# A change to a kernel

A Trainium2 kernel in raw Bass for eight cores. Each change is traced through the code before it is run; then its result is given, and at the end why.

## The inputs

From the reference program:

~~~python
D_MODEL = 1024
BATCH = 16
SEQ = 2048
DEPTH = 2
DEC_BATCH = 32
DEC_SEQ = 64
PAST_LEN = 4096
CHUNK = 64
GMLP_CHUNK = 128
GMLP_GROUPS = 4
GMLP_WIDTH = D_MODEL
GMLP_GROUP_DIM = GMLP_WIDTH // GMLP_GROUPS
HGRN_EXPAND = 128
HGRN_HEADS = D_MODEL // HGRN_EXPAND
HGRN_DK = HGRN_EXPAND
HGRN_DV = D_MODEL // HGRN_HEADS
HGRN_QK_WIDTH = HGRN_HEADS * HGRN_DK
HGRN_WIDTH = HGRN_HEADS * HGRN_DV
HGRN_BLOCK = 16
N_BRANCH = 2
IN_SIZES = (GMLP_WIDTH, GMLP_WIDTH, GMLP_WIDTH, HGRN_QK_WIDTH, HGRN_QK_WIDTH, HGRN_WIDTH, HGRN_WIDTH, D_MODEL, D_MODEL)
IN_COLS = sum(IN_SIZES)
EPS = 1e-6
kernel_name = "gmlp_hgrn2_gated_streaming_step"
def setup_inputs(seed: int = 0) -> dict:
    key = jax.random.key(seed)
    ks = jax.random.split(key, 24)
    nrm = jax.random.normal
    D = D_MODEL
    return {
        "x_prompt": nrm(ks[0], (BATCH, SEQ, D), jnp.float32),
        "x_sample": nrm(ks[1], (DEC_BATCH, DEC_SEQ, D), jnp.float32),
        "state_hgrn": 0.5 * nrm(ks[2], (DEPTH, DEC_BATCH, HGRN_HEADS, HGRN_DK, HGRN_DV), jnp.float32),
        "c_prompt": nrm(ks[3], (BATCH, D), jnp.float32),
        "c_sample": nrm(ks[4], (DEC_BATCH, D), jnp.float32),
        "w_ada": 0.5 * D ** -0.5 * nrm(ks[5], (DEPTH, D, 3 * D), jnp.float32),
        "b_ada": 0.01 * nrm(ks[6], (DEPTH, 3 * D), jnp.float32),
        "norm_g": 1.0 + 0.05 * nrm(ks[7], (DEPTH, D), jnp.float32),
        "w_in": D ** -0.5 * nrm(ks[8], (DEPTH, D, IN_COLS), jnp.float32),
        "ln_v_g": 1.0 + 0.05 * nrm(ks[9], (DEPTH, GMLP_WIDTH), jnp.float32),
        "ln_v_b": 0.01 * nrm(ks[10], (DEPTH, GMLP_WIDTH), jnp.float32),
        "w_s": 0.5 * GMLP_CHUNK ** -0.5 * nrm(ks[11], (DEPTH, GMLP_GROUPS, GMLP_CHUNK, GMLP_CHUNK), jnp.float32),
        "b_s": 1.0 + 0.1 * nrm(ks[12], (DEPTH, GMLP_GROUPS, GMLP_CHUNK), jnp.float32),
        "lb_raw": nrm(ks[13], (DEPTH, HGRN_QK_WIDTH), jnp.float32),
        "gnorm_g": 1.0 + 0.05 * nrm(ks[14], (DEPTH, HGRN_WIDTH), jnp.float32),
        "w_pa": GMLP_WIDTH ** -0.5 * nrm(ks[15], (DEPTH, GMLP_WIDTH, D), jnp.float32),
        "w_pb": HGRN_WIDTH ** -0.5 * nrm(ks[16], (DEPTH, HGRN_WIDTH, D), jnp.float32),
        "w_o": D ** -0.5 * nrm(ks[17], (DEPTH, D, D), jnp.float32),
        "final_g": 1.0 + 0.05 * nrm(ks[18], (D,), jnp.float32),
    }
~~~

## The kernel

This version passes the check below. Parts that the changes do not touch are left out, as marked.

~~~python
import numpy as np
import ml_dtypes
from contextlib import ExitStack
import concourse.bass as bass
import concourse.mybir as mybir
from concourse.bass_utils import run_bass_kernel_spmd
F32 = mybir.dt.float32
BF16 = mybir.dt.bfloat16
U32 = mybir.dt.uint32
AF = mybir.ActivationFunctionType
ALU = mybir.AluOpType
EPS = 1e-6
D = 1024
NT = 9
NPT = 8
NW = 3
NBLK = 30
B_Q, B_ZB, B_F, B_I, B_V, B_U, B_ZA, B_MRG, B_O, B_ADA = 0, 2, 4, 6, 8, 10, 12, 14, 22, 24
class Tick:
    def __init__(self, sem, p, s=None, first=2 * NPT, step=1):
        self.sem, self.p, self.s, self.first, self.step = sem, p, p if s is None else s, first, step
    def at(self, rnd, k):
        return self.step * (min(rnd, self.first) * self.p + max(0, rnd - self.first) * self.s + k)
# ... lines 24 to 28 left out
UNITS = unit_list()
UNIT_OF = {tl: u for u, tl in enumerate(UNITS)}
NU = len(UNITS)
def shape_of(t):
    if t < NPT:
        return dict(p=True, T=512, NB=4, seq=t // 4, first=t % 4 == 0, last=t % 4 == 3, segs=[(0, 512, t // 4)])
    return dict(p=False, T=256, NB=2, seq=None, first=True, last=True, segs=[(i * 64, i * 64 + 64, 2 + i) for i in range(4)])
def weight_order():
    out = []
# ... lines 38 to 50 stand in the diff
    dram_out = lambda name, shape, dt=F32: nc.dram_tensor(name, list(shape), dt, kind="ExternalOutput").ap()
    xp_d = dram_in("xp", [NPT, 128, 8, 512])
    xs_d = dram_in("xs", [128, 8, 256])
    cT = dram_in("cT", [128, 8, 6])
    s0 = dram_in("s0", [2, 4, 128, 8, 128])
    wall = dram_in("wall", [2, NBLK, 128, 8 * 512])
# ... lines 57 to 64 stand in the diff
    yp_d = dram_out("yp", [NPT, 128, 8, 512])
    ys_d = dram_out("ys", [128, 8, 256])
# ... lines 67 to 69 left out
    wsc = nc.dram_tensor("wsc", [2, NBLK, 128, 8 * 512], BF16).ap()
    bspd = nc.dram_tensor("bspd", [4, 128, D], F32).ap()
    with ExitStack() as es:
        def sb(name, shape, dt=F32):
            return es.enter_context(nc.sbuf_tensor("sb_" + name, list(shape), dt))
        def sem(name):
            return es.enter_context(nc.semaphore(name))
        xT = [sb(f"x{i}", [128, 8, 512]) for i in range(2)]
        hT = [sb(f"h{i}", [128, 8, 512], BF16) for i in range(2)]
        wb = [sb(f"wb{i}", [128, 8, 512], BF16) for i in range(NW)]
        S = sb("S", [128, 2, 8, 128]); Zb = sb("Zb", [128, 2, 8, 128], BF16)
        vtok = sb("vtok", [128, 4, 1024], BF16); itok = sb("itok", [128, 4, 1024], BF16)
        kdT = sb("kdT", [128, 4, 1024], BF16); szb = sb("szb", [128, 4, 1024], BF16)
        gu = sb("gu", [128, 8, 512], BF16); ktl = sb("ktl", [128, 8, 512], BF16)
        qx = sb("qx", [128, 8, 4, 192], BF16); kd = sb("kd", [128, 4, 512], BF16)
        fr = sb("fr", [128, 8, 512])
        ATs = sb("ATs", [128, 2, 4, 128], BF16); sq = sb("sq", [128, 2, 512])
        xn = sb("xn", [128, 2, 512]); xa = sb("xa", [128, 3, 512]); rT = sb("rT", [128, 512])
        WTs = sb("WTs", [128, 4, 512], BF16); Bsp = sb("Bsp", [128, 8, 128])
# ... lines 89 to 91 left out
        pv = sb("pv", [128, 2, 64]); fg = sb("fg", [128, 8]); mod = sb("mod", [128, 2, 24, 6])
        cTs = sb("cTs", [128, 8, 6]); scb = sb("scb", [128, 8, 6], BF16)
        lbv = sb("lbv", [128, 8]); lnoml = sb("lnoml", [128, 8]); bk = sb("bk", [128, 2, 8])
        st6 = sb("st6", [128, 4, 2, 2, 3]); mv = sb("mv", [128, 4, 2]); rsv = sb("rsv", [128, 4])
        ss = sb("ss", [128, 8, 4]); rg = sb("rg", [128, 8, 4]); mhalf = sb("mhalf", [128, 4])
        pbank = [es.enter_context(nc.psum_tensor(f"pb{i}", [128, 512], F32)) for i in range(8)]
# ... lines 98 to 103 stand in the diff
        bcb = itok[:, 2:4, :].rearrange("p a b -> p (a b)").bitcast(F32)
# ... lines 105 to 121 left out
        full = sem("psum_full")
        t_q = tick("silu_q", 16, 8); t_zb = tick("silu_zb", 8, 4); t_e = tick("exp_f", 8); t_L = tick("ln_f", 8)
# ... lines 124 to 132 left out
        t_fy = tick("x_final", 8, first=NT); t_mod = tick("mod", 0); t_dc = tick("dve_const", 0); t_su = tick("setup", 0)
        t_lf = tick("log_f", 8, first=NPT); t_arg = tick("k_arg", 8); t_df = tick("frame_diffs", 4); t_kd = tick("kd", 8, 16)
# ... lines 135 to 154 stand in the diff
            held = set()
            freed = [None] * 8
            st = dict(clock=0, full=0, w=-1)
            def bank(tag, tick_, value, hold=False):
                i = min((j for j in range(8) if j not in held), key=lambda j: stamp[j])
                st["clock"] += 1
                stamp[i] = st["clock"]
                if hold:
                    held.add(i)
                if freed[i] is not None:
                    e.wait_ge(freed[i][0].sem, freed[i][1])
                freed[i] = (tick_, value)
                where[tag] = i
                return pbank[i]
            def unhold(tag):
                held.discard(where[tag])
                st["clock"] += 1
                stamp[where[tag]] = st["clock"]
            def closes(tag, ins):
                st["full"] += 1
                nfull[tag] = st["full"]
                ins.then_inc(full, 1)
# ... lines 177 to 183 stand in the diff
            def mod_mm(pm, col, src):
                for j in range(4):
                    for kc in range(8):
                        ins = e.matmul(pm[:, col + j * 6:col + j * 6 + 6], lhsT=src[:, kc, j * 128:(j + 1) * 128], rhs=scb[:, kc, :], start=kc == 0, stop=kc == 7)
                return ins
# ... lines 189 to 202 left out
            for u, (t, l) in enumerate(UNITS):
                q = shape_of(t)
                T, NB = q["T"], q["NB"]
# ... lines 206 to 209 left out
                def fm_group(tag, w_, j, src, tick_, value, hold=False, chunks=False):
                    p_ = bank(tag, tick_, value, hold)
                    for kc in range(8):
                        if chunks:
                            e.wait_ge(t_h.sem, t_h.at(u, (kc + 1) * ns))
                        ins = e.matmul(p_[:, :T], lhsT=w_[:, kc, j * 128:(j + 1) * 128], rhs=src[:, kc, :T], start=kc == 0, stop=kc == 7)
                    closes(tag, ins)
                def tok_group(tag, w_, tb, tick_, value):
                    p_ = bank(tag, tick_, value)
# ... lines 219 to 235 stand in the diff
                        w, w_ = weights()
# ... lines 237 to 261 stand in the diff
                for h in range(8):
                    if h % 4 == 0:
                        w, w_ = weights()
# ... lines 265 to 271 stand in the diff
                        k = half * NB + tb
# ... lines 273 to 278 stand in the diff
                    for tb in range(4):
                        ins = e.transpose(pt[:, tb * 128:(tb + 1) * 128], kd[:, h % 4, tb * 128:(tb + 1) * 128], identb[:])
                    closes(("kt", u, h), ins)
# ... lines 282 to 314 left out
                def outputs(k):
# ... lines 316 to 319 left out
                    for i in range(4):
# ... lines 321 to 323 left out
                        if q["p"]:
                            ins = e.matmul(o_, lhsT=qx[:, h, b, 0:128], rhs=Zb[:, b % 2, h, :], start=False, stop=True)
                        else:
                            e.matmul(po[0:64, i * 128:(i + 1) * 128], lhsT=qx[:, h, b, 0:64], rhs=Zb[:, 0, h, :], start=False, stop=True)
                            ins = e.matmul(po[64:128, i * 128:(i + 1) * 128], lhsT=qx[:, h, b, 64:128], rhs=Zb[:, 1, h, :], start=False, stop=True, tile_position=(0, 64))
                    closes(("o", u, k), ins)
                def yT(h):
                    pt = bank(("yT", u, h), t_yT, t_yT.at(u, h + 1))[:, :].bitcast(BF16)
                    e.wait_ge(t_yb.sem, t_yb.at(u, 4 * (2 * (NB - 1) + h // 4) + 4))
# ... lines 333 to 340 stand in the diff
                        if d == 0:
# ... lines 342 to 346 left out
                    else:
# ... lines 348 to 352 left out
                        else:
# ... lines 354 to 356 left out
                            p_ = bank(("sp", u, fc), t_s, t_s.at(u, fc + 1))
                            for tb in range(NB):
                                ins = e.matmul(p_[:, tb * 128:(tb + 1) * 128], lhsT=vtok[:, tb, fc * 128:(fc + 1) * 128],
                                               rhs=WTs[:, 2 * var + l, (fc // 2) * 128:(fc // 2 + 1) * 128], start=True, stop=True)
# ... lines 361 to 366 stand in the diff
                    if d >= 4 and d % 2 == 0 and (d - 4) // 2 <= NS:
# ... lines 368 to 397 left out
                for dcc in range(8):
                    if dcc % 4 == 0:
                        w, w_ = weights()
# ... lines 401 to 405 left out
                if u + 1 < NU and UNITS[u + 1][0] == t:
# ... lines 407 to 413 stand in the diff
            def rstd(tag, tk, rnd, T):
                e.activation(out=rT[:, :T], in_=pbank[where[tag]][:, :T], func=AF.Ln, scale=1.0, bias=EPS)._wait_ge(full, nfull[tag]).then_inc(tk.sem, 1)
# ... lines 416 to 438 left out
            for u, (t, l) in enumerate(UNITS):
                q = shape_of(t)
                T, NB = q["T"], q["NB"]
# ... lines 442 to 449 left out
                for k in range(2 * NB):
                    half, tb = k // NB, k % NB
                    e.activation(out=szb[:, tb, half * 512:(half + 1) * 512], in_=pbank[where[("zb", u, k)]][:, :], func=AF.Silu)._wait_ge(full, nfull[("zb", u, k)]).then_inc(t_zb.sem, 1)
                if u and UNITS[u - 1][1] == 1:
# ... lines 454 to 460 stand in the diff
                        e.wait_ge(t_rel.sem, t_rel.at(u, s - 1))
                        e.activation(out=ktl[:, s - 2, :T], in_=W(r)[:, :T], func=AF.Exp, scale=1.0, bias=lnoml[:, s - 2:s - 1] if l else 0.0)._wait_ge(t_arg.sem, t_arg.at(u, s - 1)).then_inc(t_ek.sem, 1)
# ... lines 463 to 497 left out
                for d in range(ND):
                    if d < 2 * NB:
                        tb, half = d // 2, d % 2
                        if tb >= 2:
                            e.wait_ge(t_vn.sem, t_vn.at(u, tb - 1))
                        elif not q["p"] and l == 1:
                            e.wait_ge(d_vo, 32)
# ... lines 505 to 510 stand in the diff
                        if fc >= 2:
                            e.wait_ge(t_ya.sem, t_ya.at(u, fc - 1))
                        e.activation(out=E(fc % 2)[:, :T], in_=pbank[where[("za", u, fc)]][:, :T], func=AF.Silu)._wait_ge(full, nfull[("za", u, fc)]).then_inc(t_z.sem, 1)
# ... lines 514 to 523 left out
                for dc in range(8):
                    for j in range(2):
# ... lines 526 to 528 left out
                        elif dc == 0 and j == 0:
                            e.wait_ge(t_vn.sem, t_vn.at(u, NB if q["p"] else 4))
# ... lines 531 to 537 stand in the diff
                elif u + 1 < NU:
                    norm_rstd(u + 1)
                    for c in range(8):
                        h_chunk(u + 1, c)
# ... lines 542 to 555 stand in the diff
                e.tensor_tensor(out=mod[:, l, n0:n1, :], in0=pbank[where[tag]][:, 0:n * 6].rearrange("p (a b) -> p a b", b=6),
                                in1=pv[:, l, n0:n1].unsqueeze(2).to_broadcast([128, n, 6]), op=ALU.add).then_inc(t_mod.sem, 1)
            def mod_scale(l, seen):
                e.scalar_tensor_tensor(out=mod[:, l, 8:16, :], in0=mod[:, l, 8:16, :], scalar=1.0,
# ... lines 560 to 565 stand in the diff
                e.wait_ge(t_rn.sem, t_rn.at(u, 2))
# ... lines 567 to 571 left out
            def final(t):
                T = shape_of(t)["T"]
# ... lines 574 to 580 left out
            for u, (t, l) in enumerate(UNITS):
                q = shape_of(t)
                T, NB, segs = q["T"], q["NB"], q["segs"]
                NS, ns = 2 * NB, len(segs)
# ... lines 585 to 610 stand in the diff
                    if s < 8:
                        if s >= 2:
                            e.wait_ge(t_ek.sem, t_ek.at(u, s - 1))
                        e.tensor_tensor(out=W(r)[:, :T], in0=pbank[where[("f", u, s)]][:, :T], in1=L(r)[:, :T], op=ALU.add)._wait_ge(t_L.sem, t_L.at(u, s + 1)).then_inc(t_w.sem, 1)
# ... lines 615 to 622 left out
                    if s < 8:
# ... lines 624 to 630 left out
                        e.tensor_tensor(out=halves(C(r)[:, :T]), in0=halves(C(r)[:, :T]), in1=dd[:, s, :NB, 0:4:2].unsqueeze(3).to_broadcast([128, NB, 2, 64]), op=ALU.subtract)._wait_ge(t_ext.sem, t_ext.at(u, s + 1)).then_inc(t_rel.sem, 1)
                    if s >= 6:
                        k = 2 * (s - 6) + 1
                        if k < 2 * NB:
# ... lines 635 to 644 stand in the diff
                    late = 128 if q["p"] else 64
                    wide = lambda p0, p1, c0, c1: maskA[p0:p1, c0:c1].unsqueeze(1).to_broadcast([p1 - p0, 2, c1 - c0])
                    for pair in range(2):
                        e.copy_predicated(out=at[pair][:, :, 32:late], mask=wide(0, 128, 0, late - 32), data=pa[pair][:, :, 0:late - 32])._wait_ge(full, nfull[("A", u, k, pair)]).then_inc(t_at.sem, 1)
# ... lines 649 to 673 left out
                for d in range(ND):
                    if 1 <= d <= 2 * NB:
# ... lines 676 to 681 stand in the diff
                        e.wait_ge(t_lv.sem, t_lv.at(u, 2 * tb + 2))
                        if q["p"]:
                            e.tensor_scalar(out=vtok[:, tb, :], in0=gvt[tb % 2], scalar1=mv[:, tb, 0:1], scalar2=rsv[:, tb:tb + 1], op0=ALU.subtract, op1=ALU.mult).then_inc(t_vn.sem, 1)
# ... lines 685 to 699 left out
                    if d >= 2 * NB + 8:
                        fc = d - 2 * NB - 8
                        if fc == 0:
                            e.wait_ge(d_bs.sem, d_bs.at(u, 1))
                        if fc >= 2:
                            e.wait_ge(t_ya.sem, t_ya.at(u, fc - 1))
                        e.scalar_tensor_tensor(out=blocks(C(fc % 2)[:, :T]), in0=blocks(pbank[where[("sp", u, fc)]][:, :T]), scalar=pv[:, l, 40 + fc:41 + fc],
# ... lines 707 to 714 stand in the diff
                        if k == 1:
# ... lines 716 to 721 left out
                split = u + 1 < NU and UNITS[u + 1][0] != t
                if split:
                    normed(u + 1)
# ... lines 725 to 731 stand in the diff
                        e.scalar_tensor_tensor(out=x_[:, dcc, c0:c1], in0=pbank[where[("wo", u, dcc)]][:, c0:c1], scalar=mod[:, l, 16 + dcc, sq_:sq_ + 1],
                                               in1=x_[:, dcc, c0:c1], op0=ALU.mult, op1=ALU.add).then_inc(t_xu.sem, 1)
                if u + 1 < NU and not split:
# ... lines 735 to 749 stand in the diff
                        e.wait_ge(tk.sem, tk.at(rnd, 2 * (c - 2)))
                    e.tensor_tensor(out=xa[:, 0 if c == 0 else 1 + c % 2, :T], in0=x_[:, c, :T], in1=x_[:, c, :T], op=ALU.mult).then_inc(tk.sem, 1)
                    if c:
                        e.tensor_tensor(out=xa[:, 0, :T], in0=xa[:, 0, :T], in1=xa[:, 1 + c % 2, :T], op=ALU.add)._wait_ge(tk.sem, tk.at(rnd, 2 * c)).then_inc(tk.sem, 1)
            def norm_sums(u):
                t, l = UNITS[u]
                if u:
                    e.wait_ge(full, nfull[("norm", u - 1)])
# ... lines 758 to 765 stand in the diff
                sums(xT[t % 2], shape_of(t)["T"], t_ns, u)
            def final_sums(t):
                u1 = UNIT_OF[(t, 1)]
# ... lines 769 to 778 stand in the diff
                T, NB = q["T"], q["NB"]
# ... lines 780 to 784 left out
                if not q["p"] and l == 0:
# ... lines 786 to 798 stand in the diff
                    if q["p"]:
                        e.tensor_tensor(out=dd[:, hs, :NB, 4:6], in0=dd[:, hs, :NB, 3:4].to_broadcast([128, 4, NB, 2]), in1=dd[:, hs, :NB, 0:4:2], op=ALU.subtract).then_inc(t_df.sem, 1)
# ... lines 801 to 816 left out
                for s in range(8):
# ... lines 818 to 823 left out
                        diffs(0)
# ... lines 825 to 837 stand in the diff
                            crossed(2 + d)
                    if d >= 2 and d % 2 == 0 and (d - 2) // 2 < NB:
                        tb = (d - 2) // 2
                        e.tensor_scalar(out=rsv[:, tb:tb + 1], in0=mv[:, tb, 1:2], scalar1=EPS, scalar2=None, op0=ALU.add)._wait_ge(t_bn.sem, t_bn.at(u, 3 * tb + 3)).then_inc(t_lv.sem, 1)
                        e.tensor_tensor(out=rsv[:, tb:tb + 1], in0=rsv[:, tb:tb + 1], in1=mhalf[:, 0:1], op=ALU.pow)._wait_ge(t_lv.sem, t_lv.at(u, 2 * tb + 1)).then_inc(t_lv.sem, 1)
                    if d >= 6 and d % 2 == 0 and (d - 6) // 2 < NS:
# ... lines 844 to 878 stand in the diff
                fin = UNITS[u - 1][0] if u and UNITS[u - 1][1] == 1 else None
                for i in range(24):
# ... lines 881 to 891 stand in the diff
                    if i == 4 and not q["p"]:
                        e.wait_ge(full, nfull[("wo", u - 1, 7)])
# ... lines 894 to 915 left out
                    if not q["p"] and i == 18:
# ... lines 917 to 919 left out
                        e.dma_start(out=ss_out[l, 2], in_=ktl[:, :, 256:512].bitcast(F32)).then_inc(d_so, 16)
                        e.dma_start(out=ss_out[l, 3], in_=szb[:, 2:4, :].rearrange("p a b -> p (a b)").bitcast(F32).rearrange("p (h v) -> p h v", h=8)).then_inc(d_so, 16)
# ... lines 922 to 928 stand in the diff
            e.wait_ge(d_y[1], 16 * 4)
# ... lines 930 to 942 left out
    c, full, none = (s_ <= t_)[:32, :32].astype(np.float32), np.ones((32, 32)), np.zeros((32, 32))
    maskf = np.block([[full, full, full, none, c], [c, full, full, none, none],
                      [none, none, none, full, c], [none, none, none, c, none]])
    return dict(identb=identb, tril=(s_ <= t_).astype(np.float32), maskf=np.ascontiguousarray(maskf, dtype=np.float32))
def host_weights(w_ada, b_ada, norm_g, w_in, ln_v_g, ln_v_b, w_s, b_s, lb_raw, gnorm_g, w_pa, w_pb, w_o, final_g):
# ... lines 948 to 955 left out
    wall = np.ascontiguousarray(cols.reshape(2, 8, 128, NBLK, 512).transpose(0, 3, 2, 1, 4)).reshape(2, NBLK, 128, 8 * 512)
    fm = lambda v: np.ascontiguousarray(f(v).reshape(-1, 128).T)
    pv = np.empty((128, 2, 64), np.float32)
# ... lines 959 to 962 left out
    bct = np.empty((2, 2, 128, D), np.float32)
# ... lines 964 to 966 left out
    wst = np.zeros((2, 2, 128, 4, 128), np.float32)
    wst[0] = np.transpose(w_s, (0, 3, 1, 2))
    blk = np.transpose(w_s[:, :, 0:64, 0:64], (0, 3, 1, 2))
    wst[1, :, 0:64, :, 0:64] = blk
    wst[1, :, 64:128, :, 64:128] = blk
# ... lines 972 to 978 stand in the diff
    return y.transpose(2, 1, 0).reshape(y.shape[2], D)
def core_inputs(core, x_prompt, x_sample, state_hgrn, c_prompt, c_sample, shared):
    xp = np.asarray(x_prompt[2 * core:2 * core + 2], np.float32).reshape(NPT, 512, D)
# ... lines 982 to 1006 left out
~~~

## The check

Each version is built for the chip and then run in the instruction-level simulator with its race detector on. The run must end, and the outputs must be finite and agree with the reference within bounds. A version can fail by a data race, a semaphore race, a deadlock, NaN or inf, wrong values, a read of memory that it has not written, or a refusal by the build. The simulator fills memory that was never written with NaN and refuses most reads of bytes that still belong to an earlier tile.

## Change 1, to the kernel above

~~~diff
--- before.py
+++ after.py
@@ -38,13 +38,14 @@
     for u, (t, l) in enumerate(UNITS):
         for i in range(24):
             out.append((l, i))
-            if u == 1 and i < 6:
-                out.append((1, B_ADA + i))
+            if u == 1 and i in ADA_AFTER:
+                out.append((1, B_ADA + ADA_AFTER.index(i)))
     return out
-def cast_groups(l):
-    if l == 0:
-        return [(0, 1), (1, 1)] + [(b, 2) for b in range(2, 24, 2)]
-    return [(b, 2) for b in range(B_ADA, 30, 2)] + [(b, 2) for b in range(0, 24, 2)]
+ADA_AFTER = [1, 3, 5, 7, 11, 13]
+def is_cast(u, b):
+    return b >= B_ADA or u in (0, 2) or (u in (1, 3) and b % 2 == 1)
+def is_kept(u, b):
+    return b < B_ADA and ((u in (0, 2) and b % 2 == 0) or (u in (1, 3) and b % 2 == 1))
 def build_nc():
     nc = bass.Bass("TRN2", target_bir_lowering=False)
     dram_in = lambda name, shape, dt=F32: nc.dram_tensor(name, list(shape), dt, kind="ExternalInput").ap()
@@ -57,8 +58,7 @@
     pv_d = dram_in("pv", [128, 2, 64])
     fg_d = dram_in("fg", [128, 8])
     bct = dram_in("bct", [2, 2, 128, D])
-    wst = dram_in("wst", [4, 128, 512])
-    bsr = dram_in("bsr", [4, 128, 512])
+    spw_d = dram_in("spw", [128, 8, 512])
     identb_d = dram_in("identb", [128, 128], BF16)
     tril_d = dram_in("tril", [128, 128])
     maskf_d = dram_in("maskf", [128, 160])
@@ -98,6 +98,7 @@
         E, L, W, C = (lambda r, k=k: fr[:, 2 * k + r, :] for k in range(4))
         gvt = [fr[:, 2:4, :].rearrange("p a b -> p (a b)"), fr[:, 4:6, :].rearrange("p a b -> p (a b)")]
         gate = [fr[:, 2, :], fr[:, 3, :], fr[:, 4, :], fr[:, 5, :]]
+        gu4 = gu[:, :, :].rearrange("p (a c) t -> p a (c t)", a=4)
         mT = vtok[:, :, :].rearrange("p a b -> p (a b)").rearrange("p (c t) -> p c t", c=8)
         ybT = kdT[:, :, :].rearrange("p a b -> p (a b)").rearrange("p (c t) -> p c t", c=8)
         bcg = vtok[:, 2:4, :].rearrange("p a b -> p (a b)").bitcast(F32)
@@ -135,20 +136,35 @@
         t_q2 = tick("q_cross", 8, 0); t_rg = tick("o_mean", 8, 4); t_rp = tick("o_rstd", 8, 4)
         t_zu = tick("z_gu", 8); t_ns = tick("norm_sums", 15, first=NU); t_fs = tick("final_sums", 15, first=NT)
         t_lv = tick("v_rstd", 8, 4); t_S0 = tick("S_zero", 0)
-        d_c = sem("d_const"); d_k = sem("d_setup"); d_ada = [sem(f"d_ada{i}") for i in range(6)]
-        d_cast = {(l, g): sem(f"d_cast{l}_{g[0]}") for l in range(2) for g in cast_groups(l)}
-        d_w = [sem(f"d_w{i}") for i in range(NW)]; d_x = [sem("d_x0"), sem("d_x1")]; d_y = [sem("d_y0"), sem("d_y1")]
+        d_cT = sem("d_cT"); d_pv = sem("d_pv"); d_c = sem("d_const"); d_k = sem("d_setup"); d_ada = [sem(f"d_ada{i}") for i in range(6)]
+        d_p = [sem(f"d_cast{i}") for i in range(NW)]; d_st = [sem(f"d_kept{i}") for i in range(NW)]
+        d_w = [sem(f"d_w{i}") for i in range(NW)]; d_x00 = sem("d_x00"); d_x = [sem("d_x0"), sem("d_x1")]; d_y = [sem("d_y0"), sem("d_y1")]
         d_bo = sem("d_bsp_out"); d_bs = tick("d_bsp", 1, step=16); d_sp = [sem("d_sp0"), sem("d_sp1")]
         d_s0 = sem("d_s0"); d_so = sem("d_so"); d_bc = sem("d_bc"); d_vo = sem("d_vo")
         order = weight_order()
-        loaded, count = [], [0] * NW
-        for w in range(len(order)):
-            count[w % NW] += 16
-            loaded.append(count[w % NW])
-        cast_of = {(l, b): d_cast[(l, g)] for l in range(2) for g in cast_groups(l) for b in range(g[0], g[0] + g[1])}
+        unit_w, first_w = [], []
+        for u in range(NU):
+            first_w.append(len(unit_w))
+            unit_w += [u] * (24 + (6 if u == 1 else 0))
+        pos = {}
+        landed, kept, in_wsc, n_p, n_w, n_st = [], {}, {}, [0] * NW, [0] * NW, [0] * NW
+        for w, (l, b) in enumerate(order):
+            i = w % NW
+            pos[(unit_w[w], b)] = w
+            if is_cast(unit_w[w], b):
+                n_p[i] += 16
+                landed.append((d_p[i], n_p[i]))
+            else:
+                n_w[i] += 16
+                landed.append((d_w[i], n_w[i]))
+            if is_kept(unit_w[w], b):
+                n_st[i] += 16
+                kept[w] = (d_st[i], n_st[i])
+                in_wsc[(l, b)] = kept[w]
         where, nfull, used = {}, {}, {}
-        ada_land = [vtok, itok, kdT, gu, ktl, szb]
-        ada_view = [a[:, :, :].rearrange("p a b -> p (a b)").rearrange("p (c t) -> p c t", c=8) for a in ada_land]
+        ada_land = [a[:, :, :].rearrange("p a b -> p (a b)") for a in (vtok, itok, kdT, gu, ktl)] + [fr[:, 4:8, :].rearrange("p a b -> p (a b)").bitcast(BF16)]
+        bsp_out = [a[:, 2 * k:2 * k + 2, :].rearrange("p a b -> p (a b)").bitcast(F32).rearrange("p (c t) -> p c t", c=8) for a in (vtok, gu4) for k in range(2)]
+        ada_view = [a.rearrange("p (c t) -> p c t", c=8) for a in ada_land]
         block = es.enter_context(nc.Block())
         def pe_prog(e):
             stamp = [0] * 8
@@ -177,7 +193,7 @@
             def weights():
                 st["w"] += 1
                 w = st["w"]
-                e.wait_ge(d_w[w % NW], loaded[w])
+                e.wait_ge(*landed[w])
                 return w, wb[w % NW]
             def done(w):
                 used[w] = st["full"]
@@ -219,17 +235,12 @@
                     for kc in range(8):
                         ins = e.matmul(p_[:, :], lhsT=h_[:, kc, tb * 128:(tb + 1) * 128], rhs=w_[:, kc, :], start=kc == 0, stop=kc == 7)
                     closes(tag, ins)
-                ada = dict(i=0)
-                def ada_block():
-                    if u != 1:
+                def ada_block(b):
+                    if u != 1 or b not in ADA_AFTER:
                         return
-                    i = ada["i"]
-                    ada["i"] += 1
-                    if i == 0:
-                        bank(("mod", 1), t_mod, 5, hold=True)
+                    i = ADA_AFTER.index(b)
                     w, w_ = weights()
-                    ins = mod_mm(pbank[where[("mod", 1)]], i * 24, w_)
-                    closes(("ada", i), ins)
+                    closes(("ada", i), mod_mm(bank(("ada", i), t_mod, 5 + i), 0, w_))
                     done(w)
                 for h in range(8):
                     if h % 4 == 0:
@@ -237,25 +248,25 @@
                     fm_group(("q", u, h), w_, h % 4, h_, t_q, t_q.at(u, (h + 1) * nq), chunks=h == 0)
                     if h % 4 == 3:
                         done(w)
-                        ada_block()
-                if u == 0:
-                    pg = bank(("mod", 0, 1), t_mod, 4, hold=True)
-                    for b in range(2):
-                        e.wait_ge(d_ada[4 + b], 16)
-                        ins = mod_mm(pg, b * 24, ada_view[4 + b])
-                    closes(("mod", 0, 1), ins)
-                    unhold(("mod", 0, 1))
-                    e.wait_ge(t_su.sem, 16)
-                    for v in range(4):
-                        p_ = bank(("rows", v), t_su, 16 + 8 * (v + 1))
-                        closes(("rows", v), e.matmul(p_[:, :], lhsT=onesD[:], rhs=xT[1][:, v, :], start=True, stop=True))
+                        ada_block(h // 4)
                 for half in range(2):
                     w, w_ = weights()
                     for tb in range(NB):
                         k = half * NB + tb
                         tok_group(("zb", u, k), w_, tb, t_zb, t_zb.at(u, k + 1))
                     done(w)
-                    ada_block()
+                    ada_block(2 + half)
+                if u == 0:
+                    pg = bank(("mod", 0, 1), t_mod, 3, hold=True)
+                    for b in range(2):
+                        e.wait_ge(d_ada[4 + b], 16)
+                        ins = mod_mm(pg, b * 24, ada_view[4 + b])
+                    closes(("mod", 0, 1), ins)
+                    unhold(("mod", 0, 1))
+                    e.wait_ge(t_su.sem, 4)
+                    for v in range(4):
+                        p_ = bank(("rows", v), t_su, 4 + 8 * (v + 1))
+                        closes(("rows", v), e.matmul(p_[:, :], lhsT=onesD[:], rhs=xT[1][:, v, :], start=True, stop=True))
                 if u and UNITS[u - 1][1] == 1:
                     tf = UNITS[u - 1][0]
                     stat(("final", tf), t_fs, tf, shape_of(tf)["T"])
@@ -265,7 +276,7 @@
                     fm_group(("f", u, h), w_, h % 4, h_, t_w, t_w.at(u, h + 1))
                     if h % 4 == 3:
                         done(w)
-                        ada_block()
+                        ada_block(4 + h // 4)
                 for half in range(2):
                     w, w_ = weights()
                     for tb in range(NB):
@@ -273,6 +284,7 @@
                         tk = t_ia if k % 2 == 0 else t_id
                         tok_group(("i", u, k), w_, tb, tk, tk.at(u, k // 2 + 1))
                     done(w)
+                    ada_block(6 + half)
                 def kt(h):
                     e.wait_ge(t_kd.sem, t_kd.at(u, (h + 1) * (1 if q["p"] else 2)))
                     pt = bank(("kt", u, h), t_kt, t_kt.at(u, h + 1))[:, :].bitcast(BF16)
@@ -333,8 +345,6 @@
                     for tb in range(NB):
                         ins = e.transpose(pt[:, tb * 128:(tb + 1) * 128], szb[:, tb, h * 128:(h + 1) * 128], identb[:])
                     closes(("yT", u, h), ins)
-                if u == 1:
-                    unhold(("mod", 1))
                 ND = 2 * NB + 16
                 for d in range(ND):
                     if d < 2 * NB:
@@ -361,6 +371,7 @@
                             closes(("sp", u, fc), ins)
                         if fc % 4 == 3:
                             done(w)
+                            ada_block(10 + (d - 2 * NB) // 4)
                     if 1 <= d <= 4:
                         kt(2 * d - 2)
                         kt(2 * d - 1)
@@ -407,7 +418,7 @@
                     stat(("norm", u + 1), t_ns, u + 1, T)
             stat(("final", 8), t_fs, 8, 256)
         def act_prog(e):
-            e.wait_ge(d_c, 16 * 6)
+            e.wait_ge(d_cT, 16)
             e.activation(out=scb[:], in_=cTs[:], func=AF.Silu).then_inc(t_cst.sem, 1)
             e.activation(out=lbv[:], in_=lbv[:], func=AF.Sigmoid)._wait_ge(t_dc.sem, 2).then_inc(t_cst.sem, 1)
             e.activation(out=lnoml[:], in_=lbv[:], func=AF.Ln, scale=-1.0, bias=1.0)._wait_ge(t_cst.sem, 2).then_inc(t_cst.sem, 1)
@@ -454,7 +465,6 @@
                     final_rstd(UNITS[u - 1][0])
                 if u == 0:
                     e.wait_ge(t_cst.sem, 3)
-                    e.wait_ge(d_bo, 64)
                 for s in range(10):
                     r = s % 2
                     if s >= 2:
@@ -505,6 +515,8 @@
                         e.activation(out=gvt[tb % 2][:, half * 512:(half + 1) * 512], in_=pbank[where[("v", u, d)]][:, :], func=AF.Gelu_apprx_tanh)._wait_ge(full, nfull[("v", u, d)]).then_inc(t_gv.sem, 1)
                     elif d < 2 * NB + 8:
                         fc = d - 2 * NB
+                        if u == 0 and fc == 0:
+                            e.wait_ge(d_bo, 64)
                         e.activation(out=gu[:, fc, :T], in_=pbank[where[("u", u, fc)]][:, :T], func=AF.Gelu_apprx_tanh)._wait_ge(full, nfull[("u", u, fc)]).then_inc(t_gu.sem, 1)
                     else:
                         fc = d - 2 * NB - 8
@@ -531,7 +543,7 @@
                         e.activation(out=gate[k % 4][:, :T], in_=pbank[where[("g", u, k)]][:, :T], func=AF.Tanh, scale=0.5)._wait_ge(full, nfull[("g", u, k)]).then_inc(t_gt.sem, 1)
                 if split:
                     if u == 1:
-                        e.wait_ge(t_mod.sem, 7)
+                        e.wait_ge(t_mod.sem, 11)
                     norm_rstd(u + 1)
                     for c in range(8):
                         h_chunk(u + 1, c)
@@ -542,14 +554,13 @@
             final_rstd(8)
         def dve_prog(e):
             e.memset(onesD[:], 1.0 / D).then_inc(t_dc.sem, 1)
-            e.wait_ge(d_c, 16 * 6)
+            e.wait_ge(d_pv, 16)
             e.tensor_tensor(out=lbv[:], in0=pv[:, 1, 56:64], in1=pv[:, 0, 56:64], op=ALU.subtract).then_inc(t_dc.sem, 1)
             e.memset(rmask[:], 1.0).then_inc(t_dc.sem, 1)
             e.memset(rmask[:, 0:512:128], 0.0)._wait_ge(t_dc.sem, 3).then_inc(t_dc.sem, 1)
             e.memset(rmask[:, 512:768:64], 0.0).then_inc(t_dc.sem, 1)
             e.memset(mhalf[:], -0.5).then_inc(t_dc.sem, 1)
             e.memset(ATs[:], 0.0).then_inc(t_dc.sem, 1)
-            e.tensor_copy(out=maskA[:], in_=maskf[:]).then_inc(t_dc.sem, 1)
             e.tensor_scalar(out=bk[:], in0=pv[:, :, 48:56], scalar1=float(D), scalar2=None, op0=ALU.mult).then_inc(t_dc.sem, 1)
             def mod_in(l, tag, n0, n1):
                 n = n1 - n0
@@ -560,6 +571,9 @@
                                        in1=pv[:, l, 24:32].unsqueeze(2).to_broadcast([128, 8, 6]), op0=ALU.add, op1=ALU.mult)._wait_ge(t_mod.sem, seen).then_inc(t_mod.sem, 1)
             def mod_gate(l, seen):
                 e.tensor_scalar(out=mod[:, l, 16:24, :], in0=mod[:, l, 16:24, :], scalar1=0.5, scalar2=None, op0=ALU.mult)._wait_ge(t_mod.sem, seen).then_inc(t_mod.sem, 1)
+            def ada_in(i):
+                e.wait_ge(full, nfull[("ada", i)])
+                mod_in(1, ("ada", i), 4 * i, 4 * i + 4)
             def normed(u):
                 t, l = UNITS[u]
                 T = shape_of(t)["T"]
@@ -585,26 +599,30 @@
                 nq = 2 if q["p"] else 1
                 x_ = xT[t % 2]
                 if u == 0:
+                    e.wait_ge(d_c, 16 * 4)
+                    e.tensor_copy(out=maskA[:], in_=maskf[:]).then_inc(t_dc.sem, 1)
+                    e.wait_ge(d_k, 16)
+                    for v in range(4):
+                        w4 = xT[1][:, v, :].rearrange("p (g t) -> p g t", g=4)
+                        e.tensor_tensor(out=w4, in0=w4, in1=tril[:].unsqueeze(1).to_broadcast([128, 4, 128]), op=ALU.mult).then_inc(t_su.sem, 1)
+                    for v in range(4):
+                        e.tensor_copy(out=WTs[:, v, :], in_=xT[1][:, v, :])._wait_ge(t_su.sem, 4).then_inc(t_dc.sem, 1)
                     e.wait_ge(full, nfull[("mod", 0, 1)])
-                    e.tensor_tensor(out=mod[:, 0, 16:24, :], in0=pbank[where[("mod", 0, 1)]][:, 0:48].rearrange("p (a b) -> p a b", b=6),
-                                    in1=pv[:, 0, 16:24].unsqueeze(2).to_broadcast([128, 8, 6]), op=ALU.add).then_inc(t_mod.sem, 1)
+                    mod_in(0, ("mod", 0, 1), 16, 24)
                     mod_gate(0, 3)
-                    e.wait_ge(d_k, 16 * 8)
-                    for v in range(4):
-                        for g in range(4):
-                            e.tensor_tensor(out=xT[1][:, v, g * 128:(g + 1) * 128], in0=xT[1][:, v, g * 128:(g + 1) * 128], in1=tril[:], op=ALU.mult).then_inc(t_su.sem, 1)
-                    for v in range(4):
-                        e.tensor_copy(out=WTs[:, v, :], in_=xT[1][:, v, :])._wait_ge(t_su.sem, 16).then_inc(t_dc.sem, 1)
                     for v in range(4):
                         e.wait_ge(full, nfull[("rows", v)])
                         for fc in range(8):
                             g = fc // 2
-                            e.scalar_tensor_tensor(out=fr[:, 2 * v + fc // 4, (fc % 4) * 128:(fc % 4 + 1) * 128], in0=pbank[where[("rows", v)]][:, g * 128:(g + 1) * 128],
+                            e.scalar_tensor_tensor(out=bsp_out[v][:, fc, :], in0=pbank[where[("rows", v)]][:, g * 128:(g + 1) * 128],
                                                    scalar=bk[:, v % 2, fc:fc + 1], in1=xT[1][:, 4 + v, g * 128:(g + 1) * 128], op0=ALU.mult, op1=ALU.add).then_inc(t_su.sem, 1)
                 if u and UNITS[u - 1][1] == 1:
                     final(UNITS[u - 1][0])
                 if not q["p"] and l == 0:
                     e.memset(ATs[:], 0.0).then_inc(t_dc.sem, 1)
+                if u == 1:
+                    ada_in(0)
+                    ada_in(1)
                 e.wait_ge(t_q.sem, t_q.at(u, 8 * nq))
                 for s in range(10):
                     r = s % 2
@@ -635,10 +653,8 @@
                             half, tb = k // NB, k % NB
                             e.tensor_copy(out=itok[:, tb, half * 512:(half + 1) * 512], in_=pbank[where[("i", u, k)]][:, :])._wait_ge(full, nfull[("i", u, k)]).then_inc(t_id.sem, 1)
                 if u == 1:
-                    e.wait_ge(full, nfull[("ada", 5)])
-                    mod_in(1, ("mod", 1), 0, 24)
-                    mod_scale(1, 5)
-                    mod_gate(1, 5)
+                    ada_in(2)
+                    ada_in(3)
                 def masked(k):
                     pa = [pbank[where[("A", u, k, pair)]][:, 0:320].rearrange("p (i x) -> p i x", x=160) for pair in range(2)]
                     at = [ATs[:, k % 2, 2 * pair:2 * pair + 2, :] for pair in range(2)]
@@ -676,6 +692,8 @@
                         tb, half = (d - 1) // 2, (d - 1) % 2
                         e.bn_stats(st6[:, tb, half], gvt[tb % 2][:, half * 512:(half + 1) * 512])._wait_ge(t_gv.sem, t_gv.at(u, d)).then_inc(t_bn.sem, 1)
                         if half:
+                            if u == 0 and tb == 0:
+                                e.wait_ge(d_bo, 64)
                             e.bn_aggr(mv[:, tb, :], st6[:, tb].rearrange("p k o j -> p (k o) j"))._wait_ge(t_bn.sem, t_bn.at(u, 3 * tb + 2)).then_inc(t_bn.sem, 1)
                     if d >= 3 and d % 2 == 1 and (d - 3) // 2 < NB:
                         tb = (d - 3) // 2
@@ -707,8 +725,13 @@
                                                in1=Bsp[:, fc, :].unsqueeze(1).to_broadcast([128, NB, 128]), op0=ALU.mult, op1=ALU.add)._wait_ge(full, nfull[("sp", u, fc)]).then_inc(t_s.sem, 1)
                         e.wait_ge(t_zu.sem, t_zu.at(u, fc + 1))
                         e.tensor_tensor(out=gu[:, fc, :T], in0=C(fc % 2)[:, :T], in1=E(fc % 2)[:, :T], op=ALU.mult)._wait_ge(t_s.sem, t_s.at(u, fc + 1)).then_inc(t_ya.sem, 1)
+                    if u == 1 and d in (2 * NB + 5, 2 * NB + 9):
+                        ada_in(4 if d == 2 * NB + 5 else 5)
                 for h in range(4):
                     y_feat(h)
+                if u == 1:
+                    mod_scale(1, 10)
+                    mod_gate(1, 10)
                 for dc in range(8):
                     for j in range(2):
                         k = 2 * dc + j
@@ -725,7 +748,7 @@
                 if u == 0:
                     e.wait_ge(t_mod.sem, 4)
                 if u == 1:
-                    e.wait_ge(t_mod.sem, 7)
+                    e.wait_ge(t_mod.sem, 12)
                 for dcc in range(8):
                     e.wait_ge(full, nfull[("wo", u, dcc)])
                     for (c0, c1, sq_) in segs:
@@ -735,15 +758,22 @@
                     normed(u + 1)
             final(8)
         def pool_prog(e):
-            casts = [(l, g) for l in range(2) for g in cast_groups(l)]
-            at = [0]
-            def cast(n):
-                for l, (b, m) in casts[at[0]:at[0] + n]:
-                    e.dma_start(out=wsc[l, b:b + m], in_=wall[l, b:b + m]).then_inc(d_cast[(l, (b, m))], 16)
-                at[0] += n
+            nxt = [0]
+            def casts(u, i):
+                if u + i // 24 > 3:
+                    return
+                for w in range(nxt[0], pos[(u + i // 24, i % 24)] + 1):
+                    l, b = order[w]
+                    if is_cast(unit_w[w], b):
+                        if w >= NW:
+                            e.wait_ge(full, used[w - NW])
+                            if w - NW in kept:
+                                e.wait_ge(*kept[w - NW])
+                        e.dma_start(out=wb[w % NW][:, :, :].rearrange("p a b -> p (a b)"), in_=wall[l, b]).then_inc(d_p[w % NW], 16)
+                    nxt[0] = w + 1
             def ada_loads(b0, b1):
                 for b in range(b0, b1):
-                    e.dma_start(out=ada_land[b][:, :, :].rearrange("p a b -> p (a b)"), in_=wall[0, B_ADA + b]).then_inc(d_ada[b], 16)
+                    e.dma_start(out=ada_land[b], in_=wall[0, B_ADA + b]).then_inc(d_ada[b], 16)
             def sums(x_, T, tk, rnd):
                 for c in range(8):
                     if c >= 3:
@@ -758,8 +788,10 @@
                 fin = [k for k in range(NT) if UNIT_OF[(k, 1)] + 1 <= u - 1]
                 if fin:
                     e.wait_ge(full, nfull[("final", fin[-1])])
-                if l == 0:
-                    e.wait_ge(d_x[t % 2], 16 * (t // 2 + 1))
+                if u == 0:
+                    e.wait_ge(d_x00, 16)
+                elif l == 0:
+                    e.wait_ge(d_x[t % 2], 16 * (t // 2 + t % 2))
                 else:
                     u0 = UNIT_OF[(t, 0)]
                     e.wait_ge(t_xu.sem, t_xu.at(u0, 8 * len(shape_of(t)["segs"])))
@@ -769,10 +801,11 @@
                 e.wait_ge(full, nfull[("norm", min(u1 + 1, NU - 1))])
                 e.wait_ge(t_xu.sem, t_xu.at(u1, 8 * len(shape_of(t)["segs"])))
                 sums(xT[t % 2], shape_of(t)["T"], t_fs, t)
+            e.dma_start(out=xT[0][:, :, :], in_=xp_d[0]).then_inc(d_x00, 16)
             ada_loads(0, 4)
-            cast(1)
+            casts(0, 2)
+            e.dma_start(out=xT[1][:, :, :], in_=spw_d[:, :, :]).then_inc(d_k, 16)
             ada_loads(4, 6)
-            cast(5)
             norm_sums(0)
             for u, (t, l) in enumerate(UNITS):
                 q = shape_of(t)
@@ -786,13 +819,10 @@
                     e.wait_ge(full, nfull[("wo", u - 1, 7)])
                     e.memset(kd[:], 0.0).then_inc(t_S0.sem, 1)
                     e.wait_ge(t_S0.sem, 5)
-                if u == 0:
-                    e.wait_ge(t_q.sem, t_q.at(0, 4))
-                    cast(2)
-                if u == 1:
-                    cast(4)
+                casts(u, 3)
                 if u and UNITS[u - 1][1] == 1:
                     final_sums(UNITS[u - 1][0])
+                casts(u, 6)
                 def diffs(half):
                     hs = slice(4 * half, 4 * half + 4)
                     e.wait_ge(t_ext.sem, t_ext.at(u, 4 * half + 4))
@@ -825,13 +855,16 @@
                     if s >= 6:
                         decayed(2 * (s - 6))
                         decayed(2 * (s - 6) + 1)
-                    if u == 0 and s % 2:
-                        cast(1)
+                    if s in (3, 7):
+                        casts(u, 7 + s // 4)
                 diffs(1)
                 for h in range(4) if q["p"] else ():
                     crossed(h)
+                casts(u, 10)
                 ND = 2 * NB + 16
                 for d in range(ND):
+                    if d >= 2 * NB and d % 4 == 0:
+                        casts(u, 12 + (d - 2 * NB) // 4)
                     if 2 <= d <= 5:
                         decayed(2 + d)
                         if q["p"]:
@@ -844,35 +877,43 @@
                         k = (d - 6) // 2
                         e.tensor_scalar(out=ss[:, k, :], in0=ss[:, k, :], scalar1=1.0 / 128, scalar2=EPS, op0=ALU.mult, op1=ALU.add)._wait_ge(t_sq.sem, t_sq.at(u, 4 * k + 4)).then_inc(t_rg.sem, 1)
                         e.tensor_tensor(out=rg[:, k, :], in0=ss[:, k, :], in1=mhalf[:], op=ALU.pow)._wait_ge(t_rg.sem, t_rg.at(u, k + 1)).then_inc(t_rp.sem, 1)
-                    if u < 2 and d >= 6 and d % 2 == 0:
-                        cast(1)
                     if d >= 2 * NB + 8:
                         fc = d - 2 * NB - 8
                         e.wait_ge(t_gu.sem, t_gu.at(u, fc + 1))
                         e.tensor_tensor(out=E(fc % 2)[:, :T], in0=E(fc % 2)[:, :T], in1=gu[:, fc, :T], op=ALU.mult)._wait_ge(t_z.sem, t_z.at(u, fc + 1)).then_inc(t_zu.sem, 1)
+                casts(u, 16)
                 if u + 1 < NU:
+                    if UNITS[u + 1][0] == t:
+                        casts(u, 24)
                     norm_sums(u + 1)
+                casts(u, 26)
             final_sums(8)
         def sp_prog(e):
-            e.dma_start(out=cTs[:], in_=cT[:, :, :]).then_inc(d_c, 16)
-            e.dma_start(out=pv[:], in_=pv_d[:, :, :]).then_inc(d_c, 16)
+            e.dma_start(out=cTs[:], in_=cT[:, :, :]).then_inc(d_cT, 16)
+            e.dma_start(out=pv[:], in_=pv_d[:, :, :]).then_inc(d_pv, 16)
             e.dma_start(out=fg[:], in_=fg_d[:, :]).then_inc(d_c, 16)
             e.dma_start(out=tril[:], in_=tril_d[:, :]).then_inc(d_c, 16)
             e.dma_start(out=identb[:], in_=identb_d[:, :]).then_inc(d_c, 16)
             e.dma_start(out=maskf[:], in_=maskf_d[:, :]).then_inc(d_c, 16)
-            e.dma_start(out=xT[0][:, :, :], in_=xp_d[0]).then_inc(d_x[0], 16)
-            for v in range(4):
-                e.dma_start(out=xT[1][:, v, :], in_=wst[v]).then_inc(d_k, 16)
-                e.dma_start(out=xT[1][:, 4 + v, :], in_=bsr[v]).then_inc(d_k, 16)
+            def keep(w):
+                if w in kept:
+                    l, b = order[w]
+                    e.wait_ge(*landed[w])
+                    e.dma_start(out=wsc[l, b], in_=wb[w % NW][:, :, :].rearrange("p a b -> p (a b)")).then_inc(kept[w][0], 16)
             w = 0
             def load(n):
                 nonlocal w
                 for w in range(w, w + n):
                     l, b = order[w]
-                    e.wait_ge(cast_of[(l, b)], 16)
-                    if w >= NW:
-                        e.wait_ge(full, used[w - NW])
-                    e.dma_start(out=wb[w % NW][:, :, :].rearrange("p a b -> p (a b)"), in_=wsc[l, b]).then_inc(d_w[w % NW], 16)
+                    if not is_cast(unit_w[w], b):
+                        e.wait_ge(*in_wsc[(l, b)])
+                        if w >= NW:
+                            e.wait_ge(full, used[w - NW])
+                            if w - NW in kept:
+                                e.wait_ge(*kept[w - NW])
+                        e.dma_start(out=wb[w % NW][:, :, :].rearrange("p a b -> p (a b)"), in_=wsc[l, b]).then_inc(d_w[w % NW], 16)
+                    if w:
+                        keep(w - 1)
                 w += 1
             for u, (t, l) in enumerate(UNITS):
                 q = shape_of(t)
@@ -881,11 +922,11 @@
                     if i == 2 and u:
                         e.wait_ge(t_s.sem, t_s.at(u, 0))
                         e.dma_start(out=Bsp[:, :, :].rearrange("p a b -> p (a b)"), in_=bspd[(0 if q["p"] else 2) + l]).then_inc(d_bs.sem, 16)
-                    if i == 3 and u == 0:
-                        e.wait_ge(t_su.sem, 16 + 32)
+                    if i == 8 and u == 0:
+                        e.wait_ge(t_su.sem, 4 + 32)
                         for v in range(4):
-                            e.dma_start(out=bspd[v].rearrange("p (a b) -> p a b", a=2), in_=fr[:, 2 * v:2 * v + 2, :]).then_inc(d_bo, 16)
-                    if i == 9 and u == 0:
+                            e.dma_start(out=bspd[v].rearrange("p (a b) -> p a b", a=8), in_=bsp_out[v]).then_inc(d_bo, 16)
+                    if i == 11 and u == 0:
                         e.wait_ge(d_bo, 64)
                         e.dma_start(out=Bsp[:, :, :].rearrange("p a b -> p (a b)"), in_=bspd[0]).then_inc(d_bs.sem, 16)
                         e.dma_start(out=xT[1][:, :, :], in_=xp_d[1]).then_inc(d_x[1], 16)
@@ -922,7 +963,7 @@
                     if q["p"] and q["last"] and i == 18:
                         e.wait_ge(t_S.sem, t_S.at(u, 32))
                         e.dma_start(out=sp_out[l, q["seq"]], in_=S[:, l]).then_inc(d_sp[l], 16)
-                    load(2 if u == 1 and i < 6 else 1)
+                    load(2 if u == 1 and i in ADA_AFTER else 1)
             e.wait_ge(t_fy.sem, t_fy.at(8, 8))
             e.dma_start(out=ys_d[:, :, :], in_=xT[0][:, :, 0:256]).then_inc(d_y[0], 16)
             e.wait_ge(d_y[0], 16 * 5)
@@ -972,7 +1013,8 @@
     bsr = np.empty((2, 2, 128, 512), np.float32)
     bsr[0] = b_s.reshape(2, 1, 512)
     bsr[1] = np.concatenate([b_s[:, :, 0:64], b_s[:, :, 0:64]], axis=2).reshape(2, 1, 512)
-    return dict(wall=wall, pv=pv, fg=fm(final_g), bct=bct, wst=wst.reshape(4, 128, 512), bsr=bsr.reshape(4, 128, 512))
+    spw = np.concatenate([wst.reshape(4, 128, 512), bsr.reshape(4, 128, 512)]).transpose(1, 0, 2)
+    return dict(wall=wall, pv=pv, fg=fm(final_g), bct=bct, spw=np.ascontiguousarray(spw))
 def feature_major(x):
     return np.ascontiguousarray(x.T.reshape(8, 128, -1).transpose(1, 0, 2))
 def token_major(y):
~~~

### Trace

1. The hunks, in order.
- `weight_order`: layer 1's six ada blocks now follow blocks 1, 3, 5, 7, 11, 13 of unit 1. `is_cast` and `is_kept` replace `cast_groups`.
- Inputs: `wst` and `bsr` merge into `spw`. `gu4` is a view of `gu`.
- Semaphores: `d_cT`, `d_pv`, `d_p`, `d_st`, `d_x00` are new, and `landed`, `kept`, `in_wsc` hold counts. `ada_land[5]` becomes `fr[:, 4:8]`, and `bsp_out` lies in `vtok` and `gu`.
- PE: `weights` waits `landed`. Each ada block takes its own bank. The setup matmuls move after zb.
- ACT: waits on `d_cT`, `d_bo` and `t_mod` 11.
- DVE: setup is reordered, `ada_in(0..5)` is spread over unit 1, and `t_mod` reaches 12.
- Pool: f32-to-bf16 DMAs go straight into `wb`. `xT[0]` and `spw` loads are issued here.
- SP: `keep` writes `wb` to `wsc`, and `load` skips cast blocks. Bsp steps move to i = 8 and 11.
- Host: `spw` is built as [128, 8, 512].

2. Weight slots. Unit 0 casts w = 0..23 and keeps even blocks; w = 0, 1, 2 need no wait. w = 3 waits `full, used[0]` and, since w = 0 is kept, `kept[0]`. In unit 1 even blocks come through `e.wait_ge(*in_wsc[(l, b)])`, and odd ones are cast and kept. Can two DMAs share one `d_p[i]` or `d_st[i]` count? The next writer of a slot waits `used[w - NW]`, which follows PE's wait for the full landing, and waits `kept[w - NW]` too. One DMA is in flight per semaphore, as the Trainium skill's DMA page asks. The pool issues the casting DMAs, which that page also requires. Closed.

3. x counts. `xp_d[0]` uses `d_x00`. For t = 1 the wait is 16*(0+1); for t = 2, 16*(1+0); for t = 3, 16*(1+1); for t = 8, 16*4. Each equals the loads left on that semaphore. Closed.

4. Constants. `d_c` now carries fg, tril, identb, maskf, and DVE waits 16*4. `t_dc` runs onesD 1, lbv 2, rmask 3 to 5, mhalf 6, ATs 7, bk 8, maskA 9, WTs 10 to 13; the total is unchanged. ACT waits `t_dc` 2 before reading `lbv`. Waits elsewhere on `t_dc` are in lines left out. The four tril products raise `t_su` to 4, and the 32 Bsp rows raise it to 36; SP waits 4 + 32. Closed.

5. Setup landing places. `ada_land[5]` covers the W and C rows of `fr`. DVE waits `nfull[("mod", 0, 1)]` before its f loop writes W, so PE has read the block. `bsp_out` covers `vtok[:, 0:4]` and `gu4[:, 0:4]`, and those ada blocks (0 and 3) are read by the first mod group. DMA out of them is counted by `d_bo`; ACT waits 64 before writing `gu`, and DVE waits 64 at tb = 0 before `bn_aggr`, ahead of the first `vtok` write. The `d_x[1]` load into `xT[1]` follows `t_su` 36. Closed.

6. `t_mod` counts. Unit 0 reaches 4. `ada_in(i)` brings it to 5 + i, so `bank(("ada", i), t_mod, 5 + i)` names the right release; the last gives 10. `mod_scale(1, 10)` gives 11, which ACT waits for, and `mod_gate(1, 10)` gives 12. The numbers agree.

7. Where PE issues the ada blocks in unit 1. NB = 4 for a prompt unit, so 2*NB = 8 and d runs 0..23. `ada_block(h // 4)` after h = 7 is block 1, i = 0; zb gives i = 1, f gives i = 2, i gives i = 3. DVE takes 0 and 1 before its f loop and 2 and 3 after it. In the d loop, `if fc % 4 == 3:` precedes `ada_block(10 + (d - 2 * NB) // 4)`. At d = 11 that is block 10, skipped; at d = 15 block 11, i = 4; at d = 19 block 12, skipped; at d = 23 block 13, i = 5. So ada 5 closes only at PE's last trip, after za and sp of fc = 7.

8. Where DVE takes them. `if u == 1 and d in (2 * NB + 5, 2 * NB + 9):` gives d = 13 for ada 4 and d = 17 for ada 5. Each begins with `e.wait_ge(full, nfull[("ada", i)])`. At d = 13 DVE waits for PE's trip 15. Whether PE's output groups at d = 14 need DVE work of later trips depends on lines left out, so that one is open.

9. At d = 17 DVE waits for PE's trip 23. Can PE reach it? By the end of trip 17's fc block DVE has done fc = d - 2*NB - 8 = 0 and 1. Its `scalar_tensor_tensor` on `("sp", u, 2)`, which increments `t_s` to `at(u, 3)`, belongs to d = 18, behind `ada_in(5)` in DVE's own stream. PE takes an sp bank with `bank(("sp", u, fc), t_s, t_s.at(u, fc + 1))`, and a reuse of that bank waits `freed[i]`, that value.

10. Banks by hand. PE must still take za and sp for fc = 2..7: za2 sp2 za3 sp3 za4 sp4 za5 sp5 za6 sp6 za7 sp7, then ada 5. `bank` picks the least recently taken of at most eight. With nothing between them, za6 is the ninth and takes za2's bank; sp6 takes sp2's bank and executes a wait for `t_s.at(u, 3)`. Any output or yT group in between only brings the reuse earlier. That wait needs DVE's fc = 2, DVE needs ada 5, and ada 5 is behind sp6 on PE.

11. Does another path release it? The ACT side is stuck too: `if fc >= 2: e.wait_ge(t_ya.sem, t_ya.at(u, fc - 1))`. za4 needs `t_ya` 3, and DVE has given only 2, so za4's bank is not freed either. PE needs six sp results (2..7) unread in PSUM plus za4..7 unread, ten banks, against eight. The Trainium skill's PSUM page gives eight banks of 2 KiB per partition, and one [128, 512] fp32 tile fills one. No schedule gets round this; the waits are in fixed engine streams.

12. Remaining places. `mod_scale(1, 10)` and the `t_mod` 11 and 12 waits come after the loop and would be in order. The pool's `casts(u, 12 + ...)` waits on `used` within its own d loop; its balance against PE depends on lines left out. `keep(w - 1)` trails by one block, and the last kept block lies in unit 3, so none is missed. The host `spw` transpose gives [128, 8, 512], matching the load.

13. Forecast. The slot, count and landing checks close. The deciding fault is `ada_in(5)` at d = 2*NB + 9, six trips before PE produces that group, while PE needs DVE's sp trips to get banks. The cycle is certain on every schedule in unit 1. The possible stall of ada 4 at d = 13 would end the same way, only sooner. The run is expected to stop with PE, ACT and DVE waiting on each other.

Verdict before the run: it deadlocks (chance of passing: 5 in 100).

### Result

The version deadlocked.

~~~text
DeadlockException: Deadlock detected!
simulate(): machine quiescent with 10 timeline(s) still parked — deadlock:
  Core 0: PE waits for DVE, DVE waits for PE.
  Core 0: PE is stuck at I-1948 (EventSemaphore, just before kernel.py:236): mod (Sem141) is 6 and must be >= 7. DVE I-29024 (TensorTensor, kernel.py:567) would add 1, but comes 2 instructions after I-29022, where DVE is stuck; 5 more instructions would add to it.
  Core 0: DVE is stuck at I-29022 (TensorCopy, kernel.py:654): psum_full (Sem100) is 194 and must be >= 195. PE I-1956 (Matmult, kernel.py:236) would add 1, but comes 8 instructions after I-1948, where PE is stuck; 2532 more instructions would add to it.
  Core 0: ACT is stuck at I-23795 (Activation, kernel.py:515): psum_full (Sem100) is 194 and must be >= 197. PE I-1956 (Matmult, kernel.py:236) would add 1, but comes 8 instructions after I-1948, where PE is stuck; 2532 more instructions would add to it.
  Core 0: SP is stuck at I-37997 (EventSemaphore, just before kernel.py:914): psum_full (Sem100) is 194 and must be >= 196. PE I-1956 (Matmult, kernel.py:236) would add 1, but comes 8 instructions after I-1948, where PE is stuck; 2532 m
~~~

## Trying a fix

PE waits for `mod` 7, the release of the bank taken as `("ada", 2)`. After f7, PE takes ada 2, then i0 to i6: eight banks. i7 is the ninth and gets ada 2's bank. DVE stands at its copy of i7 (s = 9, k = 7), needing `psum_full` 195, while `ada_in(2)`, moved behind the f loop by the change, follows it. ACT's 197 is v0. The message is cut in SP's entry. A repair can drain ada 2 before that copy. A stall of the opposite kind, from a drain too early in DVE's stream, sits at ada 5, which steps 9 to 11 traced, and may sit at ada 4, which step 8 left open: drain ada 4 after sp 0 and ada 5 after `y_feat(3)`. In unit 1 the inserted blocks also shift slots: the pool's casts of 13 and 15 await blocks 11 and 13, closed by PE at trips 15 and 23, but are issued at trips 12 and 20. Stall there is likely.

~~~diff
--- before.py
+++ after.py
@@ -652,7 +652,8 @@
                         if k < 2 * NB:
                             half, tb = k // NB, k % NB
+                            if u == 1 and k == 7:
+                                ada_in(2)
                             e.tensor_copy(out=itok[:, tb, half * 512:(half + 1) * 512], in_=pbank[where[("i", u, k)]][:, :])._wait_ge(full, nfull[("i", u, k)]).then_inc(t_id.sem, 1)
                 if u == 1:
-                    ada_in(2)
                     ada_in(3)
                 def masked(k):
@@ -726,9 +727,10 @@
                         e.wait_ge(t_zu.sem, t_zu.at(u, fc + 1))
                         e.tensor_tensor(out=gu[:, fc, :T], in0=C(fc % 2)[:, :T], in1=E(fc % 2)[:, :T], op=ALU.mult)._wait_ge(t_s.sem, t_s.at(u, fc + 1)).then_inc(t_ya.sem, 1)
-                    if u == 1 and d in (2 * NB + 5, 2 * NB + 9):
-                        ada_in(4 if d == 2 * NB + 5 else 5)
+                    if u == 1 and d == 2 * NB + 8:
+                        ada_in(4)
                 for h in range(4):
                     y_feat(h)
                 if u == 1:
+                    ada_in(5)
                     mod_scale(1, 10)
                     mod_gate(1, 10)
@@ -865,5 +867,5 @@
                 for d in range(ND):
                     if d >= 2 * NB and d % 4 == 0:
-                        casts(u, 12 + (d - 2 * NB) // 4)
+                        casts(u, 12 + (d - 2 * NB) // 4 - (1 if u == 1 and d % 8 == 4 else 0))
                     if 2 <= d <= 5:
                         decayed(2 + d)
~~~

Ada 2 closes before i0, so DVE can drain it before the copy of i7 and PE gets its bank. Ada 4 closes before sp 0 and ada 5 right after sp 7, so their drains wait only for groups that PE can reach. The order of `t_mod` counts stays 5 to 12. The pool's unit 1 casts now follow the closings as in unit 0. Bank use by left-out output and yT groups, and a race hidden so far, are the risks. Chance of passing: 70 in 100.

The patched version deadlocked.

~~~text
DeadlockException: Deadlock detected!
simulate(): machine quiescent with 7 timeline(s) still parked — deadlock:
  Core 0: PE is stuck at I-5374 (EventSemaphore, just before kernel.py:231): d_cast2 (Sem168) is 384 and must be >= 400. Everything found on this core that adds to it has run; PL I-35985 (DMACopy, kernel.py:774) is the last in program order.
  Core 0: SP is stuck at I-38122 (EventSemaphore, just before kernel.py:904): d_cast2 (Sem168) is 384 and must be >= 400. Everything found on this core that adds to it has run; PL I-35985 (DMACopy, kernel.py:774) is the last in program order.
  Core 0: DVE is stuck at I-30039 (TensorScalarPtr, kernel.py:744): psum_full (Sem100) is 595 and must be >= 598. PE I-5383 (Matmult, kernel.py:231) would add 1, but comes 9 instructions after I-5374, where PE is stuck; 2131 more instructions would add to it.
[cut]
~~~

### A second try, on top of the first

The run shows the bank cycle of unit 1 gone; another fault that it hid now shows. PE and SP need `d_cast2` at 400, the 25th cast into slot 2, and the pool's last cast left 384. Counted from `weight_order`, slot 2 gets 8 casts in unit 0, 6 in unit 1, 8 in unit 2, and in unit 3 blocks 5, 11, 17, 23. The 25th is block 17 of unit 3. `casts(3, 16)` stops at block 16, and `casts(3, 26)` computes 3 + 1 > 3 and returns, so 17, 19, 21 and 23 are never cast. The change's early return is the slip; the same call in units 0 to 2 reaches them. DVE waits behind PE; the rest of the message is cut. The repair caps the target at block 23 of unit 3 instead of returning. Later calls then find an empty range.

~~~diff
--- before.py
+++ after.py
@@ -763,7 +763,5 @@
             nxt = [0]
             def casts(u, i):
-                if u + i // 24 > 3:
-                    return
-                for w in range(nxt[0], pos[(u + i // 24, i % 24)] + 1):
+                for w in range(nxt[0], pos[min((u + i // 24, i % 24), (3, 23))] + 1):
                     l, b = order[w]
                     if is_cast(unit_w[w], b):
~~~

The call at the end of unit 3 now issues the last four casts, after `norm_sums(4)`, in the same place as in units 0 to 2. Slot 2 then reaches 416, and `keep` stores blocks 17 to 23 for later units. The new risk is that `norm_sums(4)` awaits the x load of t = 2, in a left-out SP line; it is likely issued before SP reaches `keep` of block 17. Later units, not yet run, may hide another fault. Chance of passing: 77 in 100.

The patched version passed the check.

The passing run confirms that the bank cycle and the missing casts are gone; it was not run on a chip. The first try says that the change moved `ada_in(2)` behind the f loop, which is wrong: the old drain, `mod_in(1, ("mod", 1), 0, 24)`, stood there too. What the change made new is that the bank rotates instead of being held. The patches cure both faults. The ada blocks stay spread, and the casts still go straight into `wb`; blocks 13 and 15 are cast later in unit 1. That shift and the moved drains of ada 4 and ada 5 were not tested alone, so the stall called likely, which leans on left-out lines, is unproven. The forecast's early x load was likewise a guess.

## Why change 1 failed

A rotating bank that DVE reads must be drained, in DVE's own stream, before DVE waits for the group that reuses it. Before the change, the held bank `("mod", 1)` kept the f and i groups of unit 1 off it. The second fault has its own rule: a helper that issues all casts up to a target must be given a target that reaches the last cast. The old `cast_groups` covered every block in `weight_order`, whatever the unit. Both waits are fixed in engine order, and the Trainium skill's hang page counts unsatisfiable semaphore waits among the causes of hangs, so a chip would hang too.

The trace in hindsight. The forecast outcome came by a different cycle. Step 13 is false where it says "The deciding fault is `ada_in(5)`" and calls that cycle certain: the run stopped earlier in unit 1, at ada 2 and i group k = 7. Step 7 had the deciding facts, "2 and 3 after it", but did not count the eight i groups that follow ada 2.

Step 13 is also false where it says "The slot, count and landing checks close": the odd blocks 17 to 23 of unit 3 are never cast in the failing version, so PE and `keep` wait for a landing that never comes. Step 12's "none is missed" holds only for `keep` trailing by one block; it does not show that each kept block is cast. Step 12's look at the pool's calls stopped before `casts(u, 26)`.

The ada 5 cycle of steps 9 to 11 was never reached by a run. By the printed lines it looks real, PE trip 23 against DVE d = 17, and the patched version takes ada 5 after `y_feat(3)`. The doubt about ada 4 in step 8 stays open, since the patched version moves that drain as well. What step 5 says of the first mod group rests on left-out lines.

To carry over. When a held PSUM bank becomes rotating ones, count the groups taken after each new tile up to the reuse of its bank, and check that its reader comes earlier in its own engine's stream than any wait on the group that reuses the bank, or on a later group. When a loop issues work up to a target, check the last target against the last block that anyone waits for.
